# A change to a kernel

A Trainium2 kernel in raw Bass. Each change is traced through the code before it is run; then its result is given, and at the end why.

## The inputs

From the reference program:

~~~python
D_MODEL = 1024
BATCH = 1
SEQ = 1024
DEPTH = 1
DEC_BATCH = 8
DEC_SEQ = 16
PAST_LEN = 512
CHUNK = 64
PLE_DIM = 256
EPS = 1e-6
N_BRANCH = 3
SC_WIDTH = D_MODEL
SC_KERNEL = 3
SSM_INNER = 2 * D_MODEL
SSM_HEAD_DIM = 64
SSM_HEADS = SSM_INNER // SSM_HEAD_DIM
SSM_GROUPS = 4
SSM_STATE = 128
SSM_CONV = 4
SSM_CONV_DIM = SSM_INNER + 2 * SSM_GROUPS * SSM_STATE
CF_WIDTH = D_MODEL
CF_KERNEL = 31
FF_DIM = 2816
FF_KERNEL = 3
OFF_SC = N_BRANCH * D_MODEL
OFF_Z = OFF_SC + 3 * SC_WIDTH
OFF_XBC = OFF_Z + SSM_INNER
OFF_DT = OFF_XBC + SSM_CONV_DIM
OFF_CF = OFF_DT + SSM_HEADS
N_IN = OFF_CF + 2 * CF_WIDTH
kernel_name = "hybrid_streaming_encoder_step"
~~~

The reference program's inputs, by name, type and shape:

~~~text
x_prompt: float32 [1, 1024, 1024]
x_sample: float32 [8, 16, 1024]
p_prompt: float32 [1, 1, 1024, 256]
p_sample: float32 [1, 8, 16, 256]
state_short_conv: float32 [1, 8, 2, 1024]
state_ssm_conv: float32 [1, 8, 3, 3072]
state_ssm: float32 [1, 8, 32, 64, 128]
state_cf_conv: float32 [1, 8, 30, 1024]
state_ffn_conv: float32 [1, 8, 2, 5632]
g_mix: float32 [1, 1024]
w_in: float32 [1, 1024, 13344]
sc_conv_w: float32 [1, 3, 1024]
w_sc_out: float32 [1, 1024, 1024]
ssm_conv_w: float32 [1, 4, 3072]
ssm_conv_b: float32 [1, 3072]
ssm_dt_bias: float32 [1, 32]
ssm_a_log: float32 [1, 32]
ssm_d: float32 [1, 32]
ssm_norm_g: float32 [1, 2048]
w_ssm_out: float32 [1, 2048, 1024]
cf_conv_w: float32 [1, 31, 1024]
cf_conv_b: float32 [1, 1024]
cf_ln_g: float32 [1, 1024]
cf_ln_b: float32 [1, 1024]
w_cf_out: float32 [1, 1024, 1024]
w_o: float32 [1, 1024, 1024]
g_ffn: float32 [1, 1024]
w_up: float32 [1, 1024, 5632]
ff_conv_w: float32 [1, 3, 5632]
ff_conv_b: float32 [1, 5632]
w_down: float32 [1, 2816, 1024]
g_ple: float32 [1, 1024]
w_ple_gate: float32 [1, 1024, 1024]
w_ple_proj: float32 [1, 256, 1024]
g_final: float32 [1024]
~~~

## The kernel

This version passes the check below. Parts that the changes do not touch are left out, as marked.

~~~python
from contextlib import ExitStack, contextmanager
import concourse.bass as bass
from concourse import mybir
F32 = mybir.dt.float32
F32R = mybir.dt.float32r
ALU = mybir.AluOpType
ACT = mybir.ActivationFunctionType
ds = bass.ds
P = 128
D = 1024
TP = 1024
NS, TS = 8, 16
T = TP + NS * TS
NB, BW = 3, T // 3
KD = D // P
HEADS, HD, GROUPS, NST = 32, 64, 4, 128
HG = HEADS // GROUPS
INNER = HEADS * HD
XBC = INNER + 2 * GROUPS * NST
# ... lines 20 to 23 left out
OFF_SC = 3 * D
OFF_Z = OFF_SC + 3 * D
OFF_XBC = OFF_Z + INNER
# ... lines 27 to 31 left out
CK = 31
CPAD = CK - 1
CSEG = CPAD + TS
CFW = CPAD + TP + NS * CSEG
FF_PARTS = (8, 8, 6)
TB_STATE, TB_TAPS, TB_LNG, TB_LNB, TB_GFFN, TB_GPLE, TB_NORM, TB_PROMPT = 0, 16, 19, 20, 21, 22, 23, 25
# ... lines 38 to 44 stand in the diff
    "once_in": (("small_in", 80), ("vs_store", 16), ("out_ssm_p", 16), ("vs_in", 16), ("gf_in", 16)),
    "states_out": (("cf_new_out", 576), ("conv_new_out", 256), ("ff_new_out", 128)),
    "op_in": (("ya_in", 128), ("yc_in", 128), ("yb1_in", 128), ("yb2_in", 128)),
    "op_rg": (("yb1_rg", 32), ("yb2_rg", 32)),
    "op_norm": (("yc_norm", 8), ("yb1_norm", 8), ("yb2_norm", 8)),
    "op_hi": (("ya_hi", 8), ("yc_hi", 8), ("yb1_hi", 8), ("yb2_hi", 8), ("wo_hi", 8)),
    "op_done": (("ya_op", 8), ("yc_op", 8), ("yb1_op", 8), ("yb2_op", 8), ("wo_op", 8)),
}
# ... lines 53 to 65 stand in the diff
    out.append(("gate", 4, "N", [("w_in", 0, 8, 2 * D + t * P, 2 * P) for t in range(2)]))
    out.append(("ya", 4, "M", [("w_sc_out", 0, 8, t * P, 2 * P) for t in range(2)]))
    out.append(("yc", 2, "N", [("w_cf_out", 0, 8, t * P, 4 * P) for t in range(4)]))
    out.append(("yb1", 2, "M", [("w_ssm_out", 0, 8, t * P, 4 * P) for t in range(4)]))
    out.append(("yb2", 4, "N", [("w_ssm_out", 8, 8, t * P, 2 * P) for t in range(2)]))
    out.append(("wo", 4, "M", [("w_o", 0, 8, t * P, 2 * P) for t in range(2)]))
    first = 0
# ... lines 73 to 81 left out
        for step, adds in steps:
# ... lines 83 to 86 left out
def past(name):
    return shared(name)[1]
class Done:
# ... lines 90 to 94 left out
    def wait(self, but=0):
        v = self.n - but
        self.eng.wait_ge(self.sem, v if self.i is None else self.i * self.per + v)
    def do(self, ins):
        self.mark(ins)
        self.wait()
    @contextmanager
    def loop(self, n, per):
        first = self.n
        with self.eng.Fori(0, n) as i:
            self.i, self.per = i, per
            yield i
            assert self.n - first == per, f"{self.n - first} instructions in an iteration"
        self.i, self.n = None, first + n * per
def cols(t, base, n):
    return t[:, ds(base, n)]
def seqs(t, base, pad, shift=0, n=TS):
    seg = pad + TS
    return cols(t, base + pad + TP, NS * seg).rearrange("p (s n) -> p s n", s=NS)[:, :, pad - shift:pad - shift + n]
def tile3(ap):
    return ap.rearrange("p (b n) -> p b n", b=NB)
def tail(ap):
    return ap.rearrange("p (s n) -> p s n", n=TS)
def build(nc, A, O):
    with ExitStack() as ctx:
        sems = {}
        def S(name):
            if name not in sems:
                sems[name] = ctx.enter_context(nc.semaphore(name))
            return sems[name]
        def step(name):
            return S(shared(name)[0])
        base = (nc.sbuf_base + 63) // 64 * 64
        top = [base]
        def at(name, shape, dt, offset):
            return nc.alloc_sbuf_tensor_at(name, shape, dt, offset=offset)
# ... lines 131 to 137 left out
        m_hi, m_at = take("m_hi", KD * T, F32R)
# ... lines 139 to 143 left out
        t_sc, _ = take("t_sc", KD * 32)
        t_xbc, _ = take("t_xbc", XBC // P * 32)
        t_ff, _ = take("t_ff", 2 * FK * 32)
        wide, wide_at = take("wide", 4 * PADW)
# ... lines 148 to 155 left out
        rows = [row0, row1]
        def wcol(k):
            return k * PADW
# ... lines 159 to 165 stand in the diff
        assert KD * CFW * 4 + 9216 + 4 * 4608 <= KD * T * 8
        x_tok = at("x_tok", [P, 9 * D], F32, m_at)
        xn_tok = [at(f"xn_tok{b}", [P, D], F32, m_at + 4096 * (9 + b)) for b in range(2)]
        xt_out = [at(f"xt_out{b}", [P, D], F32, m_at + 54784 + 4096 * b) for b in range(2)]
        g_row = at("g_row", [P, D], F32, m_at + 54784 + 4096 * 2)
# ... lines 171 to 190 left out
        after = [small(f"after{m}", P) for m in range(2)]
# ... lines 192 to 220 left out
        def pieces(s, buf, at_, pad):
            two = PS[:, 3 * s:3 * s + 2, 0:BW]
            return [(two, cols(buf, at_ + pad, 2 * BW).rearrange("p (b n) -> p b n", b=2)),
                    (PS[:, 3 * s + 2, 0:TP - 2 * BW], cols(buf, at_ + pad + 2 * BW, TP - 2 * BW)),
                    (PS[:, 3 * s + 2, TP - 2 * BW:BW].rearrange("p (s n) -> p s n", n=TS), seqs(buf, at_, pad))]
        def scratch(name, rows_, n=T):
            return nc.dram_tensor(name, (rows_, n), F32, kind="Internal").ap()
# ... lines 228 to 234 stand in the diff
        rg_d = scratch("rg_d", (GROUPS + 1) * P)
        gate_d = scratch("gate_d", 3 * D)
        acc_d = scratch("acc_d", D)
        h_d = scratch("h_d", D)
        def chunk(t, j):
            return t[ds(j * P, P), :]
# ... lines 241 to 247 left out
        def first(name):
            return phases[name][3]
# ... lines 250 to 255 left out
        ps_free = [S("ps_free0"), S("ps_free1")]
        def wait_tile(eng, q):
            eng.wait_ge(tile_done, q + 2)
# ... lines 259 to 261 left out
        def wait_freed(eng, name, t, i):
            s, b, per = freed(name, t)
            eng.wait_ge(ps_free[s], i * per + b)
        def free(name, t):
            return ps_free[(first(name) + t) % 2]
# ... lines 267 to 290 left out
        cf_new = at("cf_new", [P, 2304], F32, row0_at)
# ... lines 292 to 295 left out
        def _(sp):
# ... lines 297 to 305 left out
            sp.wait_ge(step("stage_zero"), past("stage_zero") + 2)
# ... lines 307 to 323 left out
            def after_loads(name):
                if name == "xbc0":
                    sp.wait_ge(step("cf_new"), past("cf_new") + 2)
                if name[:3] == "xbc" and name != "xbc3":
                    z = int(name[3])
                    for b in range(3 * z, min(3 * z + 3, NS)):
                        dst = O["cf_s"][0, b].rearrange("r (j q c) -> r j q c", q=4, c=32)
                        for qd in range(4):
                            src = cf_new[32 * qd:32 * qd + CPAD, 0:2048].rearrange("r (j s c) -> r j s c", j=KD, s=NS)
                            sp.dma_start(dst[:, :, qd, :], src[:, :, b, :]).then_inc(step("cf_new_out"), 16)
                if name == "xbc2":
                    save_rows("cf_new_out", cf_new[:, 2048:2304], KD, 0, O["cf_p"][0, 0])
                if name == "side0":
                    sp.wait_ge(step("conv_new"), past("conv_new") + 2)
                    save_rows("conv_new_out", conv_new[:, 0:768], 24, TC_STATE, O["xbc_s"][0].rearrange("s r c -> (s r) c"))
                    save_rows("conv_new_out", conv_new[:, 0:768], 24, TC_PROMPT, O["xbc_p"][0, 0])
                    save_rows("conv_new_out", conv_new[:, 768:1024], KD, TB_STATE, O["sc_s"][0].rearrange("s r c -> (s r) c"))
                    save_rows("conv_new_out", conv_new[:, 768:1024], KD, TB_PROMPT, O["sc_p"][0, 0])
                if name == "dn2":
                    sp.wait_ge(step("ff_new"), past("ff_new") + 1)
                    save_rows("ff_new_out", ff_new, 2 * FK, TF_STATE, O["ff_s"][0].rearrange("s r c -> (s r) c"))
                    save_rows("ff_new_out", ff_new, 2 * FK, TF_PROMPT, O["ff_p"][0, 0])
            for name, (n, operand, body, qb) in phases.items():
                if n == 1:
                    load_w(name, 0, 0)
                    continue
                if name == "xbc":
# ... lines 351 to 357 stand in the diff
                        load_w(name, t, i)
                after_loads(name)
            sp.wait_ge(step("cf_new_out"), past("cf_new_out") + 16 * 36)
# ... lines 361 to 363 left out
        def _(pe):
            pe.sem_inc(tile_done, 1)
            pe.sem_inc(S("y_ps"), 2)
# ... lines 367 to 374 left out
            def tile(name, t, i):
# ... lines 376 to 382 left out
                pe.wait_ge(ps_free[fs], i * per + fb - 1)
# ... lines 384 to 393 left out
            def side_unit(name, t, i, u):
                _, _, body, qb = phases[name]
                s = slot(name, t)
                if u == 0:
                    pe.wait_ge(w_lo_done, i * 2 + qb + t + 3)
                    fs, fb, per = freed(name, 1 - t)
                    pe.wait_ge(ps_free[fs], i * per + fb - (per if t == 0 else 0))
# ... lines 401 to 417 left out
            pe.wait_ge(step("ident_done"), past("ident_done") + 1)
# ... lines 419 to 575 left out
            def wrow(m):
                return wide[:, wcol(m):wcol(m) + T]
# ... lines 578 to 610 left out
            pe.wait_ge(S("fin_done"), 9)
# ... lines 612 to 620 left out
        def _(act):
            own = Done(act, S("act_own"))
            for s in range(2):
                act.sem_inc(ps_free[s], 1)
            for name in ("v_store", "xbc_store0", "xbc_store1", "yin_store0", "yin_store1", "gate_store0",
                         "gate_store1", "ys_store", "side_store", "rg_store", "y_store0", "y_store1", "acc_store0", "acc_store1", "h_store0", "h_store1"):
                act.sem_inc(S(name), 16)
# ... lines 628 to 633 left out
            def store(name, dst, src):
                act.dma_start(dst, src).then_inc(S(name), 16)
# ... lines 636 to 643 left out
            for z, (lo, hi) in enumerate(X_LOADS):
                src = A["x_sample"].rearrange("s t d -> (s t) d").unsqueeze(1) if lo == 8 else \
                    A["x_prompt"][0][lo * P:hi * P, :].rearrange("(c p) d -> p c d", p=P)
                act.dma_start(x_tok[:, lo * D:hi * D].rearrange("p (c d) -> p c d", d=D), src).then_inc(S(f"x_in{z}"), 16)
# ... lines 648 to 650 left out
            act.wait_ge(step("eps_done"), past("eps_done") + 1)
# ... lines 652 to 675 left out
            act.wait_ge(S("n_ready"), 9)
            with act.Fori(0, 8) as i:
                split_after("cf", 0, i)
# ... lines 679 to 716 stand in the diff
            wait_freed(act, "dt", 0, 0)
            act.wait_ge(step("cf_new_out"), past("cf_new_out") + 16 * 36)
            own.do(act.activation(row0[0:HEADS, :], dt_t[0:HEADS, :], ACT.Abs))
            own.do(act.activation(row0[0:HEADS, :], row0[0:HEADS, :], ACT.Exp, scale=-1.0))
# ... lines 721 to 735 stand in the diff
                    elif t % 3 == 1:
# ... lines 737 to 744 stand in the diff
                            .then_inc(S("sc_tap"), 1)
                    else:
# ... lines 747 to 758 stand in the diff
            act.wait_ge(step("ssd_region"), past("ssd_region") + 1)
            def load_block(c, b):
                src = xbc_d.rearrange("(k p) n -> p k n", p=P)[:, :, ds(c * P, P)]
# ... lines 762 to 764 left out
            def side_out(name, t, i, u):
# ... lines 766 to 768 left out
                else:
                    wait_tile(act, i * 2 + t + first(name))
                if u == 0:
                    act.wait_ge(S("side_store"), i * 32 + 16 * (chunks + t + 1))
                act.activation(side_row[:, u * BW:(u + 1) * BW], PS[:, SIDE_BANK, 0:BW], ACT.Copy)\
                    .then_inc(free(name, t) if u == 2 else S("side_out"), 1)
# ... lines 775 to 785 left out
            def exp_rows(k, par):
                act.wait_ge(S("cum_ps"), k + 1)
                act.wait_ge(S("y_ps"), k + 1)
                act.activation(ec[par][:, :], flat(2 * par, 2), ACT.Exp).then_inc(S("e_done"), 1)
            def exp_diffs(k, par):
                act.wait_ge(S("diff_done"), k + 1)
                act.activation(lm[par][:, :], lm[par][:, :], ACT.Exp).then_inc(S("l_done"), 1)
            load_block(0, 0)
            with act.Fori(0, 4) as i:
                for b in range(2):
                    c = i * 2 + b
                    act.wait_ge(S("blk_done"), c + 1)
                    act.wait_ge(S("y_done"), c * 4 + 1)
# ... lines 799 to 806 left out
                    for g in range(GROUPS):
                        act.wait_ge(S("y_done"), c * 4 + g + 2)
# ... lines 809 to 830 left out
            for g in range(GROUPS):
# ... lines 832 to 854 left out
                act.wait_ge(S("y_done"), 34 + g)
# ... lines 856 to 871 left out
            def wrow(m):
                return wide[:, wcol(m):wcol(m) + T]
# ... lines 874 to 877 left out
            with act.Fori(0, 4) as i:
                for t in range(4):
# ... lines 880 to 882 left out
                    act.dma_start(row0[:, :], chunk(y_d, j)).then_inc(S("y_in"), 16)
# ... lines 884 to 889 left out
                    act.activation(tile3(row1[:, :]), pset(slot("z", t)), ACT.Silu).then_inc(free("z", t), 1)
# ... lines 891 to 896 left out
            stat(wrow(3), 4, rstd=False)
            stat(wrow(1), 5, scale=GROUP_SCALE)
            group_rstd(4)
            with act.Fori(0, 4) as i:
# ... lines 901 to 907 stand in the diff
                    act.activation(cols(m_hi, k * T, T), wrow(0), ACT.Copy).then_inc(step("ya_hi"), 1)
                    act.wait_ge(S("v_cent"), k + 1)
                    act.activation(wrow(2), wrow(2), ACT.Square).then_inc(S("v_sq"), 1)
                    split_after("gate", t, i)
                    act.wait_ge(S(f"gate_store{t}"), i * 16 + 16)
                    act.activation(tile3(rows[t][:, :]), pset(slot("gate", t)), ACT.Copy).then_inc(free("gate", t), 1)
# ... lines 914 to 924 left out
            for b, name, nxt, op in ((0, "ya", "yc", "ya_op"), (2, "yc", "yb1", "yc_op"),
# ... lines 926 to 931 left out
                with act.Fori(0, phases[name][0]) as i:
                    for t in range(ln):
# ... lines 934 to 939 left out
                        act.dma_start(gate_row, chunk(gate_d, k + 8 * b)).then_inc(S(f"gate_in{t % 2}"), 16)
                        if name != "ya":
# ... lines 942 to 948 stand in the diff
                            act.dma_start(cols(wide, wcol(2), T), chunk(ys_d, k + 8 * half)).then_inc(step(f"{nxt}_in"), 16)
                            if t == 0:
                                act.dma_start(cols(wide, wcol(1), T), chunk(rg_d, i + 2 * half + 1)).then_inc(step(f"{nxt}_rg"), 16)
                        act.wait_ge(S(f"gate_in{t % 2}"), i * (8 * ln) + 16 * (t // 2 + done // 2 + 1))
                        act.activation(gate_row, gate_row, ACT.Sigmoid).then_inc(S("gate_sig"), 1)
                        if name == "ya":
                            act.wait_ge(step("yc_norm"), past("yc_norm") + k + 1)
                            act.activation(cols(wide, wcol(2), T), cols(wide, wcol(2), T), ACT.Silu,
                                           scale=t_sc[:, ds(k * 32 + TB_LNG, 1)],
                                           bias=t_sc[:, ds(k * 32 + TB_LNB, 1)]).then_inc(S("yc_silu"), 1)
                            act.wait_ge(S("yc_silu"), k + 1)
                            act.activation(cols(n_hi, k * T, T), cols(wide, wcol(2), T), ACT.Copy).then_inc(step("yc_hi"), 1)
                        elif name in ("yc", "yb1"):
                            act.wait_ge(step(f"{nxt}_norm"), past(f"{nxt}_norm") + k + 1)
                            hi = m_hi if name == "yc" else n_hi
                            act.activation(cols(hi, k * T, T), cols(wide, wcol(2), T), ACT.Copy).then_inc(step(f"{nxt}_hi"), 1)
                        split_after(name, t, i)
                        act.wait_ge(S("acc_done"), k + done + 1)
                        if name == "yb2":
                            act.activation(cols(m_hi, k * T, T), acc_row, ACT.Copy).then_inc(step("wo_hi"), 1)
# ... lines 969 to 973 left out
            def residual(name, src_d, squares=None):
                with act.Fori(0, 4) as i:
                    for t in range(2):
                        k = i * 2 + t
                        act.wait_ge(S(f"h_store{t}"), i * 16 + 16 * (n_res[0] // 2 + 1))
                        act.dma_start(rows[t][:, :], chunk(src_d, k)).then_inc(S(f"res_in{t}"), 16)
# ... lines 980 to 986 left out
            def norm(n_before):
# ... lines 988 to 990 left out
                for k in range(KD):
# ... lines 992 to 994 left out
                    act.dma_start(rows[k % 2][:, :], chunk(h_d, k)).then_inc(S(f"np_in{k % 2}"), 16)
# ... lines 996 to 998 left out
            def norm_hi(m):
                k = m % KD
                act.wait_ge(S("np_scaled"), m + 1)
                act.activation(n_hi[:, k * T:(k + 1) * T], cols(wide, wcol(2 + k % 2), T), ACT.Copy).then_inc(S("np_hi"), 1)
# ... lines 1003 to 1005 left out
            for p, n in enumerate(FF_PARTS):
                with act.Fori(0, n) as i:
                    for t in range(2):
                        if t == 1:
                            act.wait_ge(S("ff_conv"), i * 2 + 2 * f0 + 3)
                            act.activation(cols(wide, wcol(2), T), cols(wide, wcol(2), T), ACT.Silu).then_inc(S("ff_silu"), 1)
# ... lines 1012 to 1015 left out
                        act.wait_ge(S("ff_op"), i + f0 + 1)
                        c0 = (f0 + t * FK) * 32
                        act.activation(tile3(wide[:, wcol(2 + t):wcol(2 + t) + T]), pset(slot(f"up{p}", t)), ACT.Identity,
                                       scale=t_ff[:, ds(i * 32 + c0 + TF_TAPS + 2, 1)],
                                       bias=t_ff[:, ds(i * 32 + c0 + TF_BIAS, 1)]).then_inc(free(f"up{p}", t), 1)
# ... lines 1021 to 1034 left out
            def ple(i, last):
                act.wait_ge(S("fin_done"), i + 1)
                act.dma_start(row0[:, :], chunk(h_d, i)).then_inc(S("hf_in"), 16)
                if last:
                    wait_tile(act, i * 2 + first("ple"))
                else:
                    split_after("ple", 0, i)
                act.activation(tile3(row1[:, :]), pset(slot("ple", 0)), ACT.Sigmoid).then_inc(free("ple", 0), 1)
# ... lines 1043 to 1059 left out
        def _(pool):
            own = Done(pool, S("pool_own"))
            pool.sem_inc(w_lo_done, 2)
            for name in ("xbc_state", "sc_state", "ff_state"):
                pool.sem_inc(S(name), 2)
            pool.sem_inc(S("cf_summed"), 1)
# ... lines 1066 to 1072 left out
            def at_register():
                pool.sem_inc(S("pool_waits"), 1)
            pool.memset(cf_stage[:, :], 0.0).then_inc(step("stage_zero"), 1)
            pool.memset(wide[:, 0:2688], 0.0).then_inc(step("stage_zero"), 1)
            pool.memset(eps[:, :], EPS).then_inc(step("eps_done"), 1)
            own.do(pool.memset(ident[:, :], 0.0))
            pool.affine_select(out=ident[:, :], in_=ident[:, :], compare_op=ALU.not_equal, fill=1.0, base=0,
                               pattern=[[-1, P]], channel_multiplier=1).then_inc(step("ident_done"), 1)
            pool.memset(ones[:, :], 1.0 / D).then_inc(step("ones_done"), 1)
# ... lines 1082 to 1086 left out
            pool.memset(v_in[:, :].rearrange("p (j n) -> p j n", j=KD)[:, :, 0:CPAD], 0.0).then_inc(step("v_pads"), 1)
            pool.memset(v_sum[:, :], 0.0).then_inc(step("vs_zero"), 1)
            pool.wait_ge(step("cf_state"), past("cf_state") + 1)
            with own.loop(8, 3) as i:
# ... lines 1091 to 1094 left out
                own.do(pool.tensor_copy(seqs(v_in, i * CFW, CPAD, CPAD, CPAD), old))
                pool.wait_ge(ps_free[1], i + 2)
                at_register()
                own.mark(pool.tensor_copy(old, seqs(v_in, i * CFW, CPAD, CPAD - TS, CPAD)))
                own.mark(pool.tensor_copy(cols(s_cfp, i * 32, CPAD), cols(v_in, i * CFW + TP, CPAD)))
# ... lines 1100 to 1113 stand in the diff
                    at_register()
                    own.mark(pool.tensor_copy(seqs(wide, wcol(t % 2), PAD, 3, 3), rows_))
                    own.wait()
                    pool.sem_inc(S("xbc_pads"), 1)
                    wait_freed(pool, "xbc", t, i)
                    at_register()
# ... lines 1120 to 1132 stand in the diff
                        pool.wait_ge(step("dt_done"), past("dt_done") + 2)
                        pool.wait_ge(S("sc_conv"), j + 1)
                        at_register()
                        own.do(pool.tensor_copy(seqs(wide, wcol(h), PAD, 2, 2), rows_))
                        pool.sem_inc(S("sc_pads"), 1)
                        wait_freed(pool, "sc", t, i)
                        at_register()
# ... lines 1140 to 1147 stand in the diff
                own.do(pool.memset(tri[m][:, :], 1.0))
                own.do(pool.memset(after[m][:, :], 1.0))
                own.do(pool.affine_select(out=tri[m][:, :], in_=tri[m][:, :], compare_op=ALU.is_ge, fill=0.0, base=0,
# ... lines 1151 to 1165 left out
            pool.sem_inc(step("ssd_consts"), 7)
# ... lines 1167 to 1198 left out
            pool.wait_ge(S("y_done"), 37)
# ... lines 1200 to 1214 left out
            with pool.Fori(0, 4) as i:
                for t in range(2):
# ... lines 1217 to 1221 left out
                    pool.tensor_tensor(var, var, wide[:, wcol(2):wcol(2) + T], ALU.add).then_inc(S("var_sum"), 1)
# ... lines 1223 to 1226 left out
            def squares(name, before):
                pool.memset(cols(wide, 0, T), 0.0).then_inc(S("sq_sum"), 1)
# ... lines 1229 to 1239 left out
            for m in range(2):
                pool.memset(wide[:, wcol(m):wcol(m) + PAD], 0.0).then_inc(step("pads2"), 1)
            f0 = 0
            for p, n in enumerate(FF_PARTS):
                with own.loop(n, 4) as i:
                    for t in range(2):
# ... lines 1246 to 1251 left out
                        pool.sem_inc(S("ff_pads"), 1)
# ... lines 1253 to 1255 left out
                        pool.tensor_copy(cols(t_ff, i * 32 + (f0 + t * FK) * 32 + TF_PROMPT, 2),
                                         wide[:, wcol(t) + PAD + TP - 2:wcol(t) + PAD + TP]).then_inc(S("ff_state"), 1)
# ... lines 1258 to 1262 left out
                else:
                    pool.wait_ge(S("ff_op"), FK + 1)
# ... lines 1265 to 1268 left out
            lo_next("ple", 0, 7)
        @block.vector
        def _(v):
# ... lines 1272 to 1278 stand in the diff
                for w, shift in taps:
                    scalar = w_col(w)
                    out.append((acc[0], cols(buf, at_ + pad - shift, TP), scalar))
                    out.append((acc[1], seqs(buf, at_, pad, shift), scalar))
                return out
            def add_taps(ops, sem_=None, goes_on=False):
                for n_, (acc, src, scalar) in enumerate(ops):
                    if n_ >= 2 or goes_on:
                        own.wait(but=1)
                    ins = v.scalar_tensor_tensor(out=acc, in0=src, scalar=scalar, in1=acc, op0=ALU.mult, op1=ALU.add)
                    if sem_ is not None and n_ == len(ops) - 1:
                        ins.then_inc(S(sem_), 1)
                    else:
                        own.mark(ins)
# ... lines 1293 to 1313 left out
            v.sem_inc(step("cf_state"), 1)
            v.wait_ge(step("v_pads"), past("v_pads") + 1)
            with v.Fori(0, 8) as i:
                wait_tile(v, 2 * i + 1)
                v.wait_ge(ps_free[0], i + 2)
# ... lines 1319 to 1322 left out
                ins.then_inc(ps_free[1], 1)
# ... lines 1324 to 1326 left out
            own.mark(v.transpose(t_sc[:, :], wide[:, stage_sc:stage_sc + 256]))
            own.do(v.transpose(t_ff[:, :], wide[:, stage_ff:stage_ff + 2 * FK * 32]))
            v.sem_inc(step("tables"), 1)
# ... lines 1330 to 1353 stand in the diff
            own.do(v.tensor_scalar(row1[h_, :], row0[h_, :], 1.0, None, ALU.add))
            v.sem_inc(step("dt_one_plus"), 1)
            v.wait_ge(S("xbc_state"), 26)
# ... lines 1357 to 1362 left out
            own.do(v.scalar_tensor_tensor(out=da_t[h_, :], in0=d_, scalar=0.0, in1=da_t[h_, :],
                                          op0=ALU.is_equal, op1=ALU.add))
            own.do(v.tensor_tensor(da_t[h_, :], da_t[h_, :], r_, ALU.mult))
            v.scalar_tensor_tensor(out=dt_t[h_, :], in0=dt_t[h_, :], scalar=0.0, in1=da_t[h_, :],
# ... lines 1367 to 1378 stand in the diff
                              rows[h][:, TP:T].rearrange("p (s n) -> p s n", n=TS)]
                        for (src, dst), x in zip(pieces(slot("sc", t), wide, wcol(h), PAD), c_):
                            ins = v.tensor_tensor(dst, src, x, ALU.mult)
                        ins.then_inc(free("sc", t), 1)
                    if t % 3 == 2:
                        v.wait_ge(S("sc_tap"), j + 1)
# ... lines 1385 to 1396 stand in the diff
            v.sem_inc(step("conv_new"), 2)
# ... lines 1398 to 1406 stand in the diff
            def ssd_block_head(c):
                v.tensor_copy(da_cur[:, :], da_tok[:, ds(c * HEADS, HEADS)]).then_inc(S("da_cur_done"), 1)
# ... lines 1409 to 1428 left out
            def y_tokens(g, blk, bank):
# ... lines 1430 to 1434 left out
                ins.then_inc(S("y_done"), 1)
            v.wait_ge(step("ssd_consts"), past("ssd_consts") + 7)
            v.wait_ge(step("small_in"), past("small_in") + 80)
            with own.loop(4, 8) as i:
                for b in range(2):
# ... lines 1440 to 1448 left out
                    def new_state(g):
                        k = c * 4 + g
                        v.wait_ge(S("ea_last_done"), k + 1)
                        if g == 0:
                            v.wait_ge(S("h_done"), 4 * c + 1)
# ... lines 1454 to 1457 left out
                        v.tensor_tensor(st, st, PS[:, 7, :], ALU.add).then_inc(S("h_done"), 1)
# ... lines 1459 to 1475 left out
                    v.wait_ge(S("h_done"), 4 * c + 5)
                    v.sem_inc(S("blk_done"), 1)
            v.sem_inc(S("ea_last_done"), 4)
# ... lines 1479 to 1504 left out
            def wrow(m):
                return wide[:, wcol(m):wcol(m) + T]
# ... lines 1507 to 1524 left out
                    v.wait_ge(S("v_in_sem"), k * 16 + 16)
# ... lines 1526 to 1530 left out
            for name, nxt in (("ya", "yc"), ("yc", "yb1"), ("yb1", "yb2"), ("yb2", "wo")):
                n, _, body, _ = phases[name]
                ln = len(body)
                with own.loop(n, ln if name == "ya" else 0) as i:
                    for t in range(ln):
# ... lines 1536 to 1552 left out
                        else:
                            gate_row, acc = (row0[:, :], row1[:, :]) if t % 2 == 0 else (wrow(3), wrow(0))
# ... lines 1555 to 1598 left out
            for p, n in enumerate(FF_PARTS):
                with own.loop(n, 6) as i:
                    for t in range(2):
# ... lines 1602 to 1605 left out
                        taps = [(TF_TAPS + 2 - s_, s_) for s_ in range(1, 3)]
# ... lines 1607 to 1632 left out
                v.tensor_tensor(cols(h_fin, i * T, T), row0[:, :], row1[:, :], ALU.add).then_inc(S("fin_done"), 1)
# ... lines 1634 to 1660 left out
~~~

## The check

Each version is built for the chip and then run in the instruction-level simulator with its race detector on. The run must end, and the outputs must be finite and agree with the reference within bounds. A version can fail by a data race, a semaphore race, a deadlock, NaN or inf, wrong values, a read of memory that it has not written, or a refusal by the build. The simulator fills memory that was never written with NaN and refuses most reads of bytes that still belong to an earlier tile.

## Change 1, to the kernel above

~~~diff
--- before.py
+++ after.py
@@ -38,7 +38,7 @@
 TC_STATE, TC_TAPS, TC_BIAS, TC_PROMPT = 0, 24, 28, 29
 TF_STATE, TF_TAPS, TF_BIAS, TF_PROMPT = 0, 16, 19, 20
 STEPS = {
-    "pool_steps": (("stage_zero", 2), ("eps_done", 1), ("ident_done", 1), ("ones_done", 1), ("v_pads", 1), ("vs_zero", 1), ("pads1", 2), ("ssd_consts", 7), ("pads2", 2)),
+    "pool_steps": (("stage_zero", 2), ("eps_done", 1), ("ident_done", 1), ("ones_done", 1), ("v_pads", 1), ("vs_zero", 1), ("acc_zero", 1), ("pads1", 2), ("ssd_consts", 7), ("pads2", 2)),
     "dve_steps": (("cf_state", 1), ("tables", 1), ("cf_new", 2), ("dt_one_plus", 1), ("dt_done", 2), ("conv_new", 2), ("ssd_region", 1), ("rstd_done", 5), ("ff_new", 1)),
     "pe_steps": (("dt_tok_ps", 1), ("hout_ps", 1), ("ea_ps", 1)),
     "act_steps": (("dt_exp", 1), ("dt_log", 1), ("hout_done", 1), ("ea_done", 1)),
@@ -53,13 +53,13 @@
 def gemm_phases():
     out = []
     out.append(("cf", 8, "N", [("w_in", 0, 8, OFF_CF + D, P), ("w_in", 0, 8, OFF_CF, P)]))
-    out.append(("xbc", 4, "N", [("w_in", 0, 8, OFF_XBC + t * P, 6 * P) for t in range(6)]))
+    out.append(("xbc", 2, "N", [("w_in", 0, 8, OFF_XBC + t * P, 12 * P) for t in range(12)]))
     out.append(("dt", 1, "N", [("w_in", 0, 8, OFF_DT, 0)]))
     sc = []
-    for h in range(2):
+    for h in range(4):
         for part in (1, 2, 0):
-            sc.append(("w_in", 0, 8, OFF_SC + part * D + h * P, 2 * P))
-    out.append(("sc", 4, "N", sc))
+            sc.append(("w_in", 0, 8, OFF_SC + part * D + h * P, 4 * P))
+    out.append(("sc", 2, "N", sc))
     for half in range(2):
         out.append((f"side{half}", 4, "N", [("w_in", 0, 8, half * D + t * P, 2 * P) for t in range(2)]))
     out.append(("z", 4, "N", [("w_in", 0, 8, OFF_Z + t * P, 4 * P) for t in range(4)]))
@@ -159,7 +159,7 @@
         v_in = at("v_in", [P, KD * CFW], F32, m_at)
         s_cf = at("s_cf", [P, KD * NS * 32], F32, m_at + KD * CFW * 4)
         s_cfp = at("s_cfp", [P, KD * 32], F32, m_at + KD * CFW * 4 + 8192)
-        v_acc = at("v_acc", [P, T], F32, m_at + KD * CFW * 4 + 9216)
+        v_acc = [at(f"v_acc{b}", [P, T], F32, m_at + KD * CFW * 4 + (9216, 0)[b]) for b in range(2)]
         v_sum = at("v_sum", [P, T], F32, m_at + KD * CFW * 4 + 9216 + 4608)
         dt_t = at("dt_t", [P, T], F32, m_at + KD * CFW * 4 + 9216 + 2 * 4608)
         da_t = at("da_t", [P, T], F32, m_at + KD * CFW * 4 + 9216 + 3 * 4608)
@@ -228,7 +228,7 @@
         xt_d = scratch("xt_d", D)
         xbc_d = scratch("xbc_d", XBC)
         yin_d = scratch("yin_d", D)
-        v_d = scratch("v_d", D)
+        v_d = scratch("v_d", P + D)
         vs_d = scratch("vs_d", P)
         y_d = scratch("y_d", INNER)
         ys_d = scratch("ys_d", INNER)
@@ -351,7 +351,8 @@
                     for z in range(n):
                         for t in range(len(body)):
                             load_w(name, t, z)
-                        after_loads(f"xbc{z}")
+                            if t % 6 == 5:
+                                after_loads(f"xbc{2 * z + t // 6}")
                     continue
                 with sp.Fori(1 if name == "cf" else 0, n) as i:
                     for t in range(len(body)):
@@ -679,38 +680,40 @@
                 act.wait_ge(ps_free[1], i + 1)
                 act.activation(tile3(row0[:, :]), pset(0), ACT.Sigmoid).then_inc(ps_free[0], 1)
                 split_after("cf", 1, i)
-            def cf_tap(c):
+            def cf_tap(c, par):
                 act.wait_ge(S("v_store"), c * 16 + 16)
                 act.wait_ge(S("cf_summed"), c + 1)
                 w = t_cf[:, ds(c * 32 + CK - 1, 1)]
                 bias = t_cf[:, ds(c * 32 + CK, 1)]
-                act.activation(v_acc[:, 0:TP], cols(v_in, c * CFW + CPAD, TP), ACT.Identity, bias=bias, scale=w)
-                act.activation(tail(v_acc[:, TP:T]), seqs(v_in, c * CFW, CPAD), ACT.Identity, bias=bias, scale=w)\
+                act.activation(v_acc[par][:, 0:TP], cols(v_in, c * CFW + CPAD, TP), ACT.Identity, bias=bias, scale=w)
+                act.activation(tail(v_acc[par][:, TP:T]), seqs(v_in, c * CFW, CPAD), ACT.Identity, bias=bias, scale=w)\
                     .then_inc(S("cf_tap"), 1)
-            def cf_out(c):
+            def cf_out(c, par):
                 act.wait_ge(S("cf_conv"), c + 1)
-                store("v_store", chunk(v_d, c), v_acc[:, :])
-            act.wait_ge(step("tables"), past("tables") + 1)
-            with act.Fori(0, 4) as i:
-                for t in range(6):
-                    j = i * 6 + t
-                    if t == 0:
-                        cf_tap(i)
+                store("v_store", chunk(v_d, c), v_acc[par][:, :])
+            act.wait_ge(step("cf_new"), past("cf_new") + 2)
+            act.wait_ge(step("acc_zero"), past("acc_zero") + 1)
+            with act.Fori(0, 2) as i:
+                for t in range(12):
+                    j = i * 12 + t
+                    par = t // 6
+                    if t % 6 == 0:
+                        cf_tap(2 * i + par, par)
                     split_after("xbc", t, i)
                     pad, acc = wcol(t % 2), wcol(2 + t % 2)
                     act.wait_ge(S("xbc_state"), j + 1)
                     for src, dst in pieces(slot("xbc", t), wide, pad, PAD):
                         act.activation(dst, src, ACT.Copy)
-                    act.wait_ge(S(f"xbc_store{t % 2}"), i * 48 + 16 * (t // 2 + 1))
+                    act.wait_ge(S(f"xbc_store{t % 2}"), i * 96 + 16 * (t // 2 + 1))
                     act.activation(tile3(wide[:, acc:acc + T]), pset(slot("xbc", t)), ACT.Identity,
-                                   scale=t_xbc[:, ds(i * 192 + t * 32 + TC_TAPS + 3, 1)],
-                                   bias=t_xbc[:, ds(i * 192 + t * 32 + TC_BIAS, 1)]).then_inc(free("xbc", t), 1)
+                                   scale=t_xbc[:, ds(i * 384 + t * 32 + TC_TAPS + 3, 1)],
+                                   bias=t_xbc[:, ds(i * 384 + t * 32 + TC_BIAS, 1)]).then_inc(free("xbc", t), 1)
                     act.wait_ge(S("xbc_conv"), j + 3)
                     act.activation(wide[:, acc:acc + T], wide[:, acc:acc + T], ACT.Silu).then_inc(S("xbc_silu"), 1)
                     act.wait_ge(S("xbc_silu"), j + 1)
                     store(f"xbc_store{t % 2}", chunk(xbc_d, j), wide[:, acc:acc + T])
-                    if t == 5:
-                        cf_out(i)
+                    if t % 6 == 2:
+                        cf_out(2 * i + par, 1 - par)
             split_after("dt", 0, 0)
             x_ = tile3(dt_t[0:HEADS, :])
             act.activation(x_, pset(slot("dt", 0), HEADS), ACT.Identity, bias=dtb[0:HEADS, :]).then_inc(free("dt", 0), 1)
@@ -721,15 +724,17 @@
             act.activation(a_neg[0:HEADS, :], a_neg[0:HEADS, :], ACT.Exp).then_inc(step("dt_exp"), 1)
             act.wait_ge(step("dt_one_plus"), past("dt_one_plus") + 1)
             act.activation(da_t[0:HEADS, :], row1[0:HEADS, :], ACT.Ln).then_inc(step("dt_log"), 1)
-            with act.Fori(0, 4) as i:
-                for t in range(6):
-                    h = t // 3
-                    if t == 0:
-                        cf_tap(i + 4)
+            with act.Fori(0, 2) as i:
+                for t in range(12):
+                    par = t // 6
+                    h4 = t // 3
+                    h = h4 % 2
+                    if t % 6 == 0:
+                        cf_tap(2 * i + 4 + par, par)
                     if t % 3 == 0:
                         split_after("sc", t, i)
                         s_, b_, per_ = freed("sc", t + 1)
-                        act.wait_ge(ps_free[s_], i * per_ + b_ - per_)
+                        act.wait_ge(ps_free[s_], i * per_ + b_ - 3)
                         if t == 0:
                             act.wait_ge(step("dt_done"), past("dt_done") + 2)
                         act.activation(tile3(rows[h][:, :]), pset(slot("sc", t)), ACT.Copy).then_inc(free("sc", t), 1)
@@ -737,8 +742,9 @@
                         split_after("sc", t, i)
                         wait_freed(act, "sc", t, i)
                         acc = wcol(2 + h)
-                        act.wait_ge(S(f"yin_store{h}"), i * 16 + 16)
-                        w = t_sc[:, ds(i * 64 + h * 32 + TB_TAPS + 2, 1)]
+                        act.wait_ge(S(f"xbc_store{h}"), 16 * 13)
+                        act.wait_ge(S(f"yin_store{h}"), i * 32 + 16 * (h4 // 2 + 1))
+                        w = t_sc[:, ds(i * 128 + h4 * 32 + TB_TAPS + 2, 1)]
                         act.activation(wide[:, acc:acc + TP], wide[:, wcol(h) + PAD:wcol(h) + PAD + TP],
                                        ACT.Identity, scale=w)
                         act.activation(tail(wide[:, acc + TP:acc + T]), seqs(wide, wcol(h), PAD), ACT.Identity, scale=w)\
@@ -747,12 +753,13 @@
                         split_after("sc", t, i)
                         wait_freed(act, "sc", t, i)
                         acc = wcol(2 + h)
-                        store(f"yin_store{h}", chunk(yin_d, i * 2 + h), wide[:, acc:acc + T])
-                        if t == 5:
-                            cf_out(i + 4)
-            act.wait_ge(S("cf_summed"), 9)
+                        store(f"yin_store{h}", chunk(yin_d, i * 4 + h4), wide[:, acc:acc + T])
+                    if t % 6 == 2:
+                        cf_out(2 * i + 4 + par, 1 - par)
+            cf_out(8, 1)
+            act.wait_ge(S("cf_summed"), 10)
             act.dma_start(vs_d[:, :], v_sum[:, :]).then_inc(step("vs_store"), 16)
-            act.wait_ge(S("v_store"), 16 * 9)
+            act.wait_ge(S("v_store"), 16 * 10)
             act.wait_ge(S("xbc_store0"), 16 * 13)
             act.wait_ge(S("xbc_store1"), 16 * 13)
             act.wait_ge(step("vs_store"), past("vs_store") + 16)
@@ -901,7 +908,7 @@
                 for t in range(2):
                     k = i * 2 + t
                     act.wait_ge(S("var_sum"), k + 1)
-                    act.dma_start(wrow(2), chunk(v_d, k)).then_inc(S("v_in_sem"), 16)
+                    act.dma_start(wrow(2), chunk(v_d, k + 1)).then_inc(S("v_in_sem"), 16)
                     act.wait_ge(step("ya_op"), past("ya_op") + k + 1)
                     act.dma_start(wrow(0), chunk(yin_d, k)).then_inc(step("ya_in"), 16)
                     act.wait_ge(step("ya_in"), past("ya_in") + k * 16 + 16)
@@ -942,7 +949,7 @@
                             act.dma_start(acc_row, chunk(acc_d, k)).then_inc(S(f"acc_in{t % 2}"), 16)
                         if name == "ya":
                             act.wait_ge(step("yc_op"), past("yc_op") + k + 1)
-                            act.dma_start(cols(wide, wcol(2), T), chunk(v_d, k)).then_inc(step("yc_in"), 16)
+                            act.dma_start(cols(wide, wcol(2), T), chunk(v_d, k + 1)).then_inc(step("yc_in"), 16)
                         elif name in ("yc", "yb1"):
                             half = 0 if name == "yc" else 1
                             act.wait_ge(step(f"{nxt}_op"), past(f"{nxt}_op") + k + 1)
@@ -1100,14 +1107,18 @@
             own.wait()
             pool.sem_inc(S("cf_saved"), 1)
             pool.wait_ge(step("tables"), past("tables") + 1)
+            pool.wait_ge(step("cf_new"), past("cf_new") + 2)
+            pool.memset(v_acc[1][:, :], 0.0).then_inc(step("acc_zero"), 1)
             for m in range(2):
                 pool.memset(wide[:, wcol(m):wcol(m) + PAD], 0.0).then_inc(step("pads1"), 1)
-            def sum_cf(c):
+            def sum_cf(c, par):
                 pool.wait_ge(S("cf_conv"), c + 1)
-                pool.tensor_tensor(v_sum[:, :], v_sum[:, :], v_acc[:, :], ALU.add).then_inc(S("cf_summed"), 1)
-            with own.loop(4, 12) as i:
-                for t in range(6):
-                    j = i * 6 + t
+                pool.wait_ge(step("acc_zero"), past("acc_zero") + 1)
+                pool.wait_ge(S("cf_summed"), c + 1)
+                pool.tensor_tensor(v_sum[:, :], v_sum[:, :], v_acc[par][:, :], ALU.add).then_inc(S("cf_summed"), 1)
+            with own.loop(2, 24) as i:
+                for t in range(12):
+                    j = i * 12 + t
                     lo_next("xbc", t, i)
                     rows_ = cols(t_xbc, j * 32 + TC_STATE, 24).rearrange("p (s n) -> p s n", s=NS)
                     pool.wait_ge(S("xbc_conv"), j + 1)
@@ -1120,13 +1131,13 @@
                     own.mark(pool.tensor_copy(rows_, seqs(wide, wcol(t % 2), PAD, PAD - TS, 3)))
                     pool.tensor_copy(cols(t_xbc, j * 32 + TC_PROMPT, 3), wide[:, wcol(t % 2) + TP:wcol(t % 2) + TP + 3])\
                         .then_inc(S("xbc_state"), 1)
-                    if t == 5:
-                        sum_cf(i)
+                    if t % 6 == 2:
+                        sum_cf(2 * i + t // 6, 1 - t // 6)
             lo_next("dt", 0, 0)
-            with own.loop(4, 4) as i:
-                for t in range(6):
-                    h = t // 3
-                    j = i * 2 + h
+            with own.loop(2, 8) as i:
+                for t in range(12):
+                    h = t // 3 % 2
+                    j = i * 4 + t // 3
                     lo_next("sc", t, i)
                     if t % 3 == 1:
                         rows_ = cols(t_sc, j * 32 + TB_STATE, 16).rearrange("p (s n) -> p s n", s=NS)
@@ -1140,8 +1151,9 @@
                         own.mark(pool.tensor_copy(rows_, seqs(wide, wcol(h), PAD, 2 - TS, 2)))
                         pool.tensor_copy(cols(t_sc, j * 32 + TB_PROMPT, 2), wide[:, wcol(h) + PAD + TP - 2:wcol(h) + PAD + TP])\
                             .then_inc(S("sc_state"), 1)
-                    if t == 5:
-                        sum_cf(i + 4)
+                    if t % 6 == 2:
+                        sum_cf(2 * i + 4 + t // 6, 1 - t // 6)
+            sum_cf(8, 1)
             for h in range(2):
                 pool.wait_ge(S(f"yin_store{h}"), 16 * 5)
             for m in range(2):
@@ -1272,7 +1284,7 @@
             own = Done(v, S("dve_own"))
             for name in ("xbc_conv", "sc_conv", "ff_conv", "stat_out"):
                 v.sem_inc(S(name), 2)
-            for name in ("op_done", "ff_op", "fin_done", "y_done", "h_done"):
+            for name in ("cf_conv", "op_done", "ff_op", "fin_done", "y_done", "h_done"):
                 v.sem_inc(S(name), 1)
             def older_taps(buf, at_, pad, acc, taps, w_col):
                 out = []
@@ -1330,24 +1342,24 @@
             v.wait_ge(S("cf_saved"), 1)
             v.transpose(cf_new[:, 0:2048], s_cf[:, :]).then_inc(step("cf_new"), 1)
             v.transpose(cf_new[:, 2048:2304], s_cfp[:, :]).then_inc(step("cf_new"), 1)
-            def cf_taps(c, t):
+            def cf_taps(c, t, par):
                 if t == 0:
                     v.wait_ge(S("cf_tap"), c + 1)
                 taps = [(CPAD - s_, s_) for s_ in range(5 * t + 1, 5 * t + 6)]
-                add_taps(older_taps(v_in, c * CFW, CPAD, (v_acc[:, 0:TP], tail(v_acc[:, TP:T])), taps,
+                add_taps(older_taps(v_in, c * CFW, CPAD, (v_acc[par][:, 0:TP], tail(v_acc[par][:, TP:T])), taps,
                                     lambda w: t_cf[:, ds(c * 32 + w, 1)]), "cf_conv" if t == 5 else None, goes_on=t > 0)
             def acc_row(m):
                 return wide[:, wcol(m):wcol(m) + TP], tail(wide[:, wcol(m) + TP:wcol(m) + T])
             v.wait_ge(step("pads1"), past("pads1") + 2)
-            with own.loop(4, 89) as i:
-                for t in range(6):
-                    j = i * 6 + t
+            with own.loop(2, 178) as i:
+                for t in range(12):
+                    j = i * 12 + t
                     wait_freed(v, "xbc", t, i)
                     v.wait_ge(S("xbc_pads"), j + 1)
                     taps = [(TC_TAPS + 3 - s_, s_) for s_ in range(1, 4)]
                     add_taps(older_taps(wide, wcol(t % 2), PAD, acc_row(2 + t % 2), taps,
-                                        lambda w: t_xbc[:, ds(i * 192 + t * 32 + w, 1)]), "xbc_conv")
-                    cf_taps(i, t)
+                                        lambda w: t_xbc[:, ds(i * 384 + t * 32 + w, 1)]), "xbc_conv")
+                    cf_taps(2 * i + t // 6, t % 6, t // 6)
             v.wait_ge(step("dt_exp"), past("dt_exp") + 1)
             h_ = slice(0, HEADS)
             own.mark(v.tensor_scalar(a_neg[h_, :], a_neg[h_, :], -1.0, None, ALU.mult))
@@ -1367,12 +1379,12 @@
                                    op0=ALU.max, op1=ALU.add).then_inc(step("dt_done"), 1)
             v.wait_ge(step("dt_done"), past("dt_done") + 1)
             v.tensor_scalar(da_t[h_, :], dt_t[h_, :], a_neg[h_, 0:1], None, ALU.mult).then_inc(step("dt_done"), 1)
-            with own.loop(4, 65) as i:
-                for t in range(6):
-                    h = t // 3
-                    j = i * 2 + h
+            with own.loop(2, 130) as i:
+                for t in range(12):
+                    h = t // 3 % 2
+                    j = i * 4 + t // 3
                     if t % 3 == 1:
-                        wait_tile(v, i * 6 + t + first("sc"))
+                        wait_tile(v, i * 12 + t + first("sc"))
                         wait_freed(v, "sc", t - 1, i)
                         v.wait_ge(S("sc_state"), j + 1)
                         c_ = [rows[h][:, 0:2 * BW].rearrange("p (b n) -> p b n", b=2), rows[h][:, 2 * BW:TP],
@@ -1385,12 +1397,12 @@
                         v.wait_ge(S("sc_pads"), j + 1)
                         taps = [(TB_TAPS + 2 - s_, s_) for s_ in range(1, 3)]
                         add_taps(older_taps(wide, wcol(h), PAD, acc_row(2 + h), taps,
-                                            lambda w: t_sc[:, ds(i * 64 + h * 32 + w, 1)]), "sc_conv")
-                        wait_tile(v, i * 6 + t + first("sc"))
+                                            lambda w: t_sc[:, ds(i * 128 + t // 3 * 32 + w, 1)]), "sc_conv")
+                        wait_tile(v, i * 12 + t + first("sc"))
                         v.wait_ge(S("sc_conv"), j + 3)
                         acc = tile3(wide[:, wcol(2 + h):wcol(2 + h) + T])
                         v.tensor_tensor(acc, acc, pset(slot("sc", t)), ALU.mult).then_inc(free("sc", t), 1)
-                    cf_taps(i + 4, t)
+                    cf_taps(2 * i + 4 + t // 6, t % 6, t // 6)
             v.wait_ge(S("sc_state"), 10)
             own.mark(v.transpose(conv_new[:, 0:768], t_xbc[:, :]))
             own.do(v.transpose(conv_new[:, 768:1024], t_sc[:, :]))
@@ -1398,9 +1410,11 @@
             v.wait_ge(step("dt_tok_ps"), past("dt_tok_ps") + 1)
             own.mark(v.tensor_copy(dt_tok[:, :], PS[:, 0, 0:9 * HEADS]))
             own.mark(v.tensor_copy(da_tok[:, :], PS[:, 1, 0:9 * HEADS]))
-            v.wait_ge(S("cf_summed"), 9)
+            v.wait_ge(S("cf_summed"), 10)
+            own.wait()
+            v.sem_inc(step("ssd_region"), 1)
+            v.wait_ge(S("v_store"), 16 * 10)
             own.do(v.memset(h_t[:, :], 0.0))
-            v.sem_inc(step("ssd_region"), 1)
             v.sem_inc(S("blk_done"), 1)
             def by_head(x, n=HEADS):
                 return x.rearrange("p (h n) -> p h n", h=n)
~~~

### Trace

1. The hunks, in order.
- STEPS: `("acc_zero", 1)` goes between vs_zero and pads1.
- gemm_phases: xbc becomes 2 x 12 tiles, sc 2 x 12.
- `v_acc` becomes two [P, T] buffers, the second at the offset of `s_cf`.
- `v_d` gains P rows.
- SP calls `after_loads` after every sixth xbc load.
- ACT: new start waits, `par`, taps and stores for two buffers, new strides in both loops, `cf_out(8, 1)`, totals of 10.
- Both `v_d` loads read chunk k+1.
- Pool: memset of `v_acc[1]`, extra waits in `sum_cf`, loops (2, 24) and (2, 8).
- DVE: initial increment of cf_conv, loops (2, 178) and (2, 130), `ssd_region` moved, a v_store wait before the `h_t` memset.

2. Do the tiles keep their columns? xbc is `OFF_XBC + t * P` with stride 12P, so tile (i,t) is column block 12i+t. The 24 blocks match `chunk(xbc_d, j)` with j = i*12+t. sc uses parts 1, 2, 0 at h*P with stride 4P: channel 4i+h4, matching `yin_d` chunk i*4+h4. Scalars use i*384+t*32 and i*128+h4*32, which is 32 times the channel. The mapping holds.

3. Does `v_acc[1]` clobber live data? KD*CFW*4 = 8*1422*4 = 45504. `s_cf` takes 8192 bytes from there and `s_cfp` begins at +8192; `v_acc[1]` takes 4608. Of these two, only `s_cf` is covered. Its last printed reader is `v.transpose(cf_new[:, 0:2048], s_cf[:, :])`. Pool runs `pool.wait_ge(step("cf_new"), past("cf_new") + 2)` before its memset, and its own `s_cf` copies are drained by `own.wait()` before cf_saved. This closes.

4. Can that startup deadlock? DVE makes cf_new after `S("cf_saved")`, which Pool raises before waiting cf_new, and DVE waits pads1 only afterwards. ACT waits cf_new and acc_zero, both reachable. cf_new follows tables in dve_steps, so the dropped tables wait is implied. There is no cycle.

5. The buffer pipeline. Start values are v_store 16, cf_summed 1, cf_conv 1.
- c=0: `cf_tap(0, 0)` waits v_store 16 and cf_summed 1, and writes buffer 0. At t=2 `cf_out(0, 1)` waits cf_conv 1 and stores the zero buffer to chunk 0. Pool's `sum_cf(0, 1)` adds the zeros, cf_summed 2.
- c=1, t=6: `cf_tap(1, 1)` needs v_store 32 and cf_summed 2, so both readers of buffer 1 are done. At t=8 `cf_out(1, 0)` needs cf_conv 2, the end of conv 0, and stores buffer 0 to chunk 1.
- c=2 (i=1): `cf_tap(2, 0)` needs v_store 48 and cf_summed 3; buffer 0 is free.
- c=7: buffer 1; at its third tile `cf_out(7, 0)` stores conv 6.
- After the loop `cf_out(8, 1)` waits cf_conv 9 = 1+8 and stores conv 7 to chunk 8.

Totals: v_store 16+9*16 = 160, cf_summed 1+9 = 10, as waited. Only one v_store DMA is in flight, since `cf_tap(c)` waits for the full earlier count before `cf_out(c)`; the final `cf_out(8)` lacks a tap in front. Can it overlap `cf_out(7)`? Yes, but the only later wait is for 160, which needs both. The Trainium skill's DMA page warns about partial counts when DMAs share a semaphore; a wait on the full sum is not fooled.

6. Is v_sum ordered for the early `sum_cf(0)`? It waits acc_zero, which comes after vs_zero in the same cumulative semaphore, and each sum waits `cf_summed >= c+1`. The adds are therefore chained, without relying on program order among the Q7 cores.

7. DVE counts. One xbc block has 6 tiles of 6 operations, one not marked: 30 marks. cf has 60 less one: 59. 89 doubled is 178. sc has 2*3+59 = 65, doubled 130. Pool's 12 and 4 double to 24 and 8. The asserts in `loop` hold. At t=6 `goes_on` is false and `cf_tap` is waited again, so the first two operations follow ACT.

8. Stores. xbc_store: six per parity in an iteration, 96; i=1, t=11 asks 96+96 = 192 and the last store makes 208 = 16*13. yin_store: 32 per iteration; i=1, h4=3 asks 32+32 = 64, final 80 = 16*5. The added wait for 208 on xbc_store is met before sc starts and covers the reuse of `wcol(2 + h)`.

9. Does `i * per_ + b_ - 3` still protect `rows[h]`? The row is reused six tiles later, and tiles alternate between two ps_free counters, so three frees lie between. The old `per_` was 3 under alternation; it is now 6. With 3 subtracted the wait still names the free of tile t+1-6, whose DVE multiply is the row's reader. At t=6 it is that of tile 1. The body of `freed` is left out; its printed uses are generic in t and i.

10. `v_d` consumers: chunks 1 to 8 hold convs 0 to 7, and both printed loads use k+1. The array has P+D rows, so chunk 8 is in bounds. ACT waits v_store 160 before going on, so the stores land first.

11. `ssd_region` now precedes `h_t`'s memset. Does a reader see `h_t` unset? `blk_done` is still raised after `own.do(v.memset(h_t...))`, and ACT's block loop waits `blk_done >= c + 1`. ACT's loads after `ssd_region` follow its own v_store and vs_store waits. DVE's wait for 160 is met by stores ACT issues before it blocks on ssd_region, so no cycle arises. Where `h_t`, `conv_new`, `dt_tok` and the SSD constants lie is left out; an overlap with `v_acc[1]` by the earlier writes is not shown.

12. SP: `after_loads` at t=5, 11 gives xbc0, xbc1, then xbc2, xbc3, the old points. The 36 cf_new_out transfers are unchanged in number.

13. Weighing. No printed line produces a fault. The riskiest access is ACT's tap into `v_acc[1]` while its old contents are stored and summed; `act.wait_ge(S("v_store"), c * 16 + 16)` with `act.wait_ge(S("cf_summed"), c + 1)` closes it. What remains is the unseen placement of tensors written before DVE's v_store wait. The forecast is a pass.

Verdict before the run: it passes the check (chance of passing: 79 in 100).

### Result

The version passed the check.

## Why change 1 passed

A near version failed with a data race:

~~~text
RaceCondition: Single-core race (core 0)
WRITE(wide_63) without proper synchronization with prior op READ(wide_63) that updates xbc_store0 to 208, but this WRITE only waited on xbc_store0 >= 192. The prior op is SDMA packets on HWDGE queue of Activation (qActDynamicHW) engines 0,1,2,3,4,5,6,7,8,9,10,11,12,13,14,15 (#44 on engine 0).
[cut]
~~~

From that version to this one:

~~~diff
--- before.py
+++ after.py
@@ -743,4 +743,5 @@
                         wait_freed(act, "sc", t, i)
                         acc = wcol(2 + h)
+                        act.wait_ge(S(f"xbc_store{h}"), 16 * 13)
                         act.wait_ge(S(f"yin_store{h}"), i * 32 + 16 * (h4 // 2 + 1))
                         w = t_sc[:, ds(i * 128 + h4 * 32 + TB_TAPS + 2, 1)]
@@ -1411,6 +1412,8 @@
             own.mark(v.tensor_copy(da_tok[:, :], PS[:, 1, 0:9 * HEADS]))
             v.wait_ge(S("cf_summed"), 10)
+            own.wait()
+            v.sem_inc(step("ssd_region"), 1)
+            v.wait_ge(S("v_store"), 16 * 10)
             own.do(v.memset(h_t[:, :], 0.0))
-            v.sem_inc(step("ssd_region"), 1)
             v.sem_inc(S("blk_done"), 1)
             def by_head(x, n=HEADS):
~~~

The weak place is the reuse of `wide` when the xbc loop gives way to sc. The last even xbc tile (i=1, t=10) waits for `xbc_store0` at 96+96 = 192, then stores from `wcol(2)`, and that store raises the count to 208. The first sc tap (t=1, h=0) writes the same columns.

In the old kernel `cf_out(i)` followed the stores at `t == 5`. `cf_tap(4)` waited for `v_store` 80, the full count of a DMA queued behind every xbc store on ACT's queue. That likely covered them: the skill's DMA page says a semaphore increment lands only after every earlier write of that SDMA engine.

Here `if t % 6 == 2` puts the store of conv 2 (`cf_out(3, 0)`) at t=8, ahead of the stores of t=10 and t=11. The 80 that `cf_tap(4, 0)` awaits no longer says anything about those two.

The near version's message names this read: `xbc_store0` to 208 while the write had waited for 192. The write is likely the sc tap. `act.wait_ge(S(f"xbc_store{h}"), 16 * 13)` asks for 208 and closes it. The rule is that a compute write over the source of a DMA on ACT's queue must wait for the value the DMA's completion gives, or for something later that covers it, as `v_store` 80 likely did in the old kernel.

The other hunk adds `own.wait()`, raises `ssd_region` before the `h_t` memset, and puts `v.wait_ge(S("v_store"), 16 * 10)` in front of that memset. That wait guards memory whose place is not printed; no run shows that the hunk was needed.

On a chip. No chip run of this version is shown, and a pass in the simulator leaves that open.

The trace in hindsight. The forecast was right. Step 8 decided it, with the correct 192, 208 and the line that covers `wcol(2 + h)`, but it did not show that moving `cf_out` had removed the older cover, and step 13 ranked the `v_acc[1]` tap as the riskiest access instead.

Step 8 is false in "is met before sc starts": the wait stands in sc's `t % 3 == 1` branch, so it is first met at t=1 for h=0 and at t=4 for h=1, in each case before that buffer's tap.

Step 9 rested on the left-out `freed`, and step 11 left the place of `h_t` open. The pass settles both for the simulator.

To carry over. When a store whose completion is waited for moves earlier in a DMA queue, check which stores now lie behind it, and whether each buffer they read is still waited for at its full count before it is rewritten.
